# A change to a kernel

A Trainium2 kernel in Tile. Each change is traced through the code before it is run; then its result is given, and at the end why.

## The inputs

From the reference program:

~~~python
D_MODEL = 1024
BATCH = 1
SEQ = 512
DEPTH = 1
N_HEADS = 8
HEAD_DIM = 64
V_DIM = 2 * HEAD_DIM
ROPE_THETA = 10000.0
Q_BLOCK = 128
SSM_GROUP = 16
SSM_GROUPS = 32
SSM_WIDTH = SSM_GROUP * SSM_GROUPS
SSM_STATE = 64
DT_MIN = 0.001
DT_MAX = 0.1
D_FF = 2816
CONV_WIDTH = 3
EPS = 1e-6
QK_COLS = N_HEADS * 2 * HEAD_DIM
V_COLS = N_HEADS * V_DIM
GATE_COLS = 2 * D_MODEL
IN_COLS = 2 * QK_COLS + V_COLS + SSM_WIDTH + GATE_COLS
DEPTH_2 = 4
N_MIXERS = 4
N_CONV_LAYERS = (DEPTH_2 + 3) // 4
N_HGRN_LAYERS = (DEPTH_2 + 2) // 4
N_MLSTM_LAYERS = (DEPTH_2 + 1) // 4
N_SB_LAYERS = DEPTH_2 // 4
FFN_CONV = 3
CONV_WIDTH_2 = 31
HGRN_EXPAND = 128
HGRN_HEADS = D_MODEL // HGRN_EXPAND
HGRN_FDIM = HGRN_HEADS * HGRN_EXPAND
HGRN_VDIM = D_MODEL // HGRN_HEADS
HGRN_CHUNK = 32
MLSTM_INNER = 2 * D_MODEL
MLSTM_HEADS = 4
MLSTM_HDIM = MLSTM_INNER // MLSTM_HEADS
MLSTM_CONV = 4
MLSTM_QKV_BLOCK = 4
MLSTM_CHUNK = 64
SB_HEADS = 16
SB_HDIM = D_MODEL // SB_HEADS
SB_BLOCK = 128
def setup_inputs(seed=0):
    out = dict(first_inputs(seed))
    for name, value in second_inputs(seed + 1).items():
        if name != "x":
            out[name + "_2"] = value
    return out
def setup_inputs(seed=0):
    import zlib
    import numpy as np
    out = dict(_drawn_inputs(seed))
    spreads = {}
    factors = {'norm1_gain': 2.815,
     'q_norm_gain': 4.584,
     'k_norm_gain': 5.821,
     'lambda_q1': 32.119,
     'lambda_k2': 2.94,
     'subln_gain': 5.109,
     'ssm_a_re': 64.0,
     'ssm_a_im': 33.424,
     'ssm_log_dt': 200.0,
     'ssm_b_re': 47.256,
     'ssm_b_im': 47.584,
     'ssm_c_re': 47.488,
     'ssm_c_im': 47.208,
     'b_glu': 8.0,
     'norm2_gain': 3.805,
     'conv_b': 3.812,
     'ffn_conv_b_2': 6.234,
     'cc_b_pw1_2': 61.062,
     'cc_dw_b_2': 29.696,
     'cc_ln_g_2': 22.457,
     'cc_ln_b_2': 52.91,
     'cc_b_pw2_2': 12.086,
     'hg_lb_logits_2': 8.0,
     'hg_norm_g_2': 8.0,
     'ml_conv_b_2': 8.0,
     'ml_w_gates_2': 6.153,
     'ml_norm_g_2': 7.46,
     'ml_skip_2': 8.0}
    for name, (base, spread) in spreads.items():
        noise = np.random.default_rng([zlib.crc32(name.encode()), seed]).standard_normal(out[name].shape)
        drawn = base * np.exp(spread * noise) if base else spread * noise
        out[name] = jnp.asarray(drawn.astype(out[name].dtype))
    for name, factor in factors.items():
        out[name] = (out[name] * factor).astype(out[name].dtype)
    return out
~~~

## The kernel

This version passes the check below. Parts that the changes do not touch are left out, as marked.

~~~python
import math
from contextlib import ExitStack
from itertools import islice
import concourse.bass as bass
import concourse.tile as tile
import numpy as np
from concourse import mybir
F32 = mybir.dt.float32
F32R = mybir.dt.float32r
U8 = mybir.dt.uint8
AF = mybir.ActivationFunctionType
ALU = mybir.AluOpType
AX = mybir.AxisListType.X
PSUM = bass.MemoryType.PSUM
P = 128
T = 512
D = 1024
FF = 2816
DN_ALPHA = 8.0 ** 0.25
LN_EPS = 1e-5
RMS_EPS = 1e-6
NEG = -1e30
NW = 4
NS = 47
NMIX = 10
HOLDS = (0, 0), (0, 0), (0, 8)
ZSILU = 4
# ... lines 28 to 34 stand in the diff
HALF = ((0, 256), (256, 256))
def const_arrays():
    p = np.arange(P)
    cols = {}
    cols["ident"] = np.eye(P)
    cols["s32"] = (p[:, None] % 32 == np.arange(32)[None, :])
    cols["quad"] = (p[:, None] // 4 == np.arange(32)[None, :])
    cols["mask_ts"] = np.where(p[None, :] > p[:, None], NEG, 0.0)
    cols["mask_st"] = np.where(p[:, None] > p[None, :], NEG, 0.0)
    cols["mask_sst"] = np.where(p[:, None] >= p[None, :], NEG, 0.0)
    cols["ntri"] = -1.0 * (p[:, None] >= p[None, :])
    cols["chunk"] = (p[:, None] <= p[None, :]) & (p[:, None] // 32 == p[None, :] // 32)
    cols["next"] = (p[:, None] // 32 + 1 == p[None, :] // 32) & (p[:, None] // 64 == p[None, :] // 64)
    fold = np.zeros((P, 2, 4, 32))
    for m in range(4):
        fold[m, 0, :, m] = fold[8 + m, 0, :, m] = 1.0
        fold[4 + m, 1, :, m] = fold[12 + m, 1, :, m] = 1.0
    cols["fold"] = fold.reshape(P, 256)
    j, i, u = np.meshgrid(p // 32, np.arange(4), np.arange(4), indexing="ij")
    cols["span"] = (1.0 * ((i > j) & (u > j) & (u < i)) - 1.0 * ((i == j) & (u == j))).reshape(P, 16)
    inv = (1.0 / (10000.0 ** (np.arange(0, 64, 2, dtype=np.float32) / np.float32(64)))).astype(np.float32)
    ang = (np.arange(T, dtype=np.float32)[:, None] * inv[None, :]).astype(np.float32)
    c = np.cos(ang.astype(np.float64)).reshape(4, P, 32).transpose(1, 0, 2)
    s = np.sin(ang.astype(np.float64)).reshape(4, P, 32).transpose(1, 0, 2)
    cols["cos"] = c.reshape(P, 128)
    cols["sin"] = s.reshape(P, 128)
    off, where, parts = 0, {}, []
    for n, a in cols.items():
        a = np.asarray(a, np.float32)
        where[n] = (off, a.shape[1])
        off += a.shape[1]
        parts.append(a)
    return np.ascontiguousarray(np.concatenate(parts, 1)), where
class Ring:
    def __init__(self, tiles):
        self.t, self.i = tiles, 0
    def __call__(self):
        t = self.t[self.i % len(self.t)]
        self.i += 1
        return t
class Kern:
    def __init__(self, ctx, tc, a, consts, where):
        self.tc, self.nc, self.a = tc, tc.nc, a
        nc = self.nc
        E = ctx.enter_context
        self.const = E(tc.tile_pool(name="const", bufs=1))
        self.sp = E(tc.tile_pool(name="sp", bufs=NS))
        psum = E(tc.tile_pool(name="psum", bufs=1, space=PSUM))
        self.dram = E(tc.tile_pool(name="dram", bufs=1, space=bass.MemoryType.DRAM))
        self.banks = [psum.tile([P, T], F32, name=f"bank{i}") for i in range(8)]
        self.set_banks(mm=(0, 1, 2, 3), ax=(4, 5, 6, 7))
        keep = lambda n, dt=F32, w=T: self.const.tile([P, w], dt, name=n)
        many = lambda n, c, dt=F32, w=T: Ring([keep(f"{n}{i}", dt, w) for i in range(c)])
        self.raw = many("raw", 2, F32, 2048)
        self.wh, self.wl = many("wh", NW, F32R, 1024), many("wl", NW, F32R, 1024)
        self.rings = {"hf": many("hf", 6), "sq": many("sq", 2), "mix": many("mix", NMIX)}
        for n in ("vs", "qs", "m2", "var", "y0", "nb"):
            self.rings[n] = many(n, 1)
        self.rings["M"], self.rings["lnc"] = many("M", 2, F32, 48), many("lnc", 2, F32, 32)
        self.invx, self.matr = keep("invx", F32, P), keep("matr", F32R, 256)
        self.rings["edge"] = many("edge", 4, F32, 4)
        self.rings["st"] = many("st", 6, F32, 48)
        self.rings["vrow"] = many("vrow", 1)
        self.rings["cld"] = many("cld", 1, F32, 256)
        self.rings["R"] = many("R", 1, F32, 192)
        self.rings["vl"], self.rings["vm"] = many("vl", 2, F32, 256), many("vm", 2, F32, 296)
        mix = self.rings["mix"].t
        self.rings["ffn"], self.rings["am"], self.rings["acc"] = Ring(mix[:6]), Ring(mix[6:9]), Ring(mix[9:])
        self.temps = Ring(self.rings["mix"].t + self.rings["hf"].t)
        self.consts, self.where = consts, where
        n_p = sum(where[k][1] for k in ("ident", "s32", "quad"))
        cst = self.const.tile([P, n_p], F32, name="cst")
        nc.sync.dma_start(out=cst, in_=consts[:, 0:n_p])
        self.c = {k: cst[:, o:o + n] for k, (o, n) in where.items() if o < n_p}
        self.ident = self.c["ident"]
        self.ones = self.const.tile([P, P], F32, name="ones")
        nc.gpsimd.memset(self.ones, 1.0)
        self.inv1024 = self.const.tile([P, P], F32, name="inv1024")
        nc.gpsimd.memset(self.inv1024, 1.0 / 1024)
        self.maskr = None
# ... lines 115 to 119 left out
        self.bank = {k: Ring([self.banks[i] for i in v]) for k, v in names.items()}
# ... lines 121 to 126 left out
    def masks(self):
        if self.maskr is not None:
            return
        self.maskr = self.const.tile([P, 3, P], F32R, name="maskr")
        for i, m in enumerate(("mask_ts", "mask_st", "mask_sst")):
            self.nc.gpsimd.tensor_copy(out=self.maskr[:, i, :], in_=self.cload(m))
        self.identr = self.const.tile([P, P], F32R, name="identr")
        self.nc.gpsimd.tensor_copy(out=self.identr, in_=self.ident)
    def slot(self, name, dt=F32):
        return self.sp.tile([P, T], dt, tag="s", bufs=NS, name=name)
    def tmp(self, name="mix"):
        return self.rings[name]()
# ... lines 139 to 159 left out
    def psa(self):
        return self.bank["ax"]()
    def vecs(self, aps, ring="vm"):
# ... lines 163 to 175 left out
        for b in range(0, total, T):
# ... lines 177 to 184 left out
            ps = self.psa()
# ... lines 186 to 211 left out
        mm = self.nc.tensor.matmul
# ... lines 213 to 215 left out
        mm(out=out, lhsT=wl, rhs=xh, start=False, stop=False)
        return mm(out=out, lhsT=wh, rhs=xl, start=False, stop=stop)
# ... lines 218 to 223 left out
    def feat(self, blk, j, xh, xl, parts=FULL):
        n = sum(b[1] for b in blk)
        res = []
        for o, w in parts:
            ps = self.psm()[:, 0:w]
            c = slice(o, o + w)
# ... lines 230 to 236 left out
    def tok(self, blk, xh, xl):
        _, kt, tiles = blk[0]
        mm = self.nc.tensor.matmul
        for half in range(2):
            ps = self.psm().rearrange("p (t n) -> p t n", n=256)
            for t in range(2):
                tt = slice((2 * half + t) * P, (2 * half + t + 1) * P)
# ... lines 244 to 250 left out
        ps = self.psm()
        for k0, kt, tiles in blk:
# ... lines 253 to 259 left out
    def tok_steps(self, blk, xh, xl, use):
        _, kt, tiles = blk[0]
        mm = self.nc.tensor.matmul
        for half in range(2):
            ps = self.psm().rearrange("p (t n) -> p t n", n=256)
            for t in range(2):
                tt = slice((2 * half + t) * P, (2 * half + t + 1) * P)
# ... lines 267 to 276 left out
        for ps, o, w in parts:
# ... lines 278 to 283 left out
    def stat(self, i, v, q, part):
        nc = self.nc
        mm = nc.tensor.matmul
        o, w = part
        c = slice(o, o + w)
        nc.scalar.activation(out=q[:, c], in_=v[:, c], func=AF.Square)
        if i == self.ntot - 1:
            pm = None
            if self.wmean:
                pm = self.psa()[:, 0:w]
                mm(out=pm, lhsT=self.smat, rhs=self.vs[:, c], start=True, stop=False)
                mm(out=pm, lhsT=self.smat, rhs=v[:, c], start=False, stop=True)
            pe = self.psa()[:, 0:w]
# ... lines 297 to 330 left out
    def ln_scale(self, o, w, X, pool=POOLK):
        nc = self.nc
        c = slice(o, o + w)
# ... lines 334 to 358 left out
    def ln_apply(self, gx, bx, gh, bh, parts=HALF):
        nc = self.nc
        X = self.X
        if gh is not None:
            self.new_h()
        for o, w in parts:
            c = slice(o, o + w)
# ... lines 366 to 389 left out
    def rms_apply(self, g, parts=HALF, log=False):
        nc = self.nc
        self.new_h()
        for o, w in parts:
            c = slice(o, o + w)
# ... lines 395 to 404 left out
    def load_back(self, tiles=range(8)):
# ... lines 406 to 408 left out
    def load_x(self, src, between=None):
# ... lines 410 to 412 left out
        for o, w in HALF:
# ... lines 414 to 422 left out
            c = slice(o, o + w)
            for k in range(8):
                ps = self.psa()
# ... lines 426 to 432 left out
    def store_x(self, dst):
        nc = self.nc
        for t in range(4):
            for h in range(2):
                ps = self.psa()
# ... lines 438 to 446 left out
    def finish(self, dst, g, b):
# ... lines 448 to 455 left out
        xs, sums = {}, self.col([P, 4, 2, 2], "sums")
        def out(t, h):
            ps = self.psa()
# ... lines 459 to 469 left out
            nc.vector.tensor_reduce(out=m, in_=s, axis=AX, op=ALU.add)
# ... lines 471 to 491 left out
    def adaln(self, w, brow):
        nc = self.nc
        R = self.tmp("R")
        for blk in range(12):
# ... lines 496 to 504 left out
            nc.vector.tensor_reduce(out=R[:, blk * 16:(blk + 1) * 16], in_=tr.rearrange("p (b j) -> p b j", j=32),
                                    axis=AX, op=ALU.add)
            yield
        ps = self.psa()
# ... lines 509 to 531 left out
        for ps, o, w in parts:
# ... lines 533 to 558 left out
        ps, o, n = part
# ... lines 560 to 656 left out
        for x, (g, c) in enumerate(gens):
            while done[x] * n < (i + 1) * c:
                next(g, None)
                done[x] += 1
    for g, _ in gens:
        for _ in g:
            pass
def rope_tables(K, gain, name, scale):
    nc = K.nc
    g = K.const.tile([P, 64], F32, tag="gqk", bufs=2, name="g" + name)
    nc.sync.dma_start(out=g, in_=gain.partition_broadcast(P))
    AB = K.slot("AB" + name).rearrange("p (a t i) -> p a t i", a=2, i=64)
    A, B = AB[:, 0], AB[:, 1]
    cs = K.cload("cos", "sin").rearrange("p (a t i) -> p a t i", a=2, i=32)
    cos, sin = cs[:, 0], cs[:, 1]
    nc.gpsimd.tensor_scalar(out=g, in0=g, scalar1=scale, scalar2=None, op0=ALU.mult)
    lo, hi = slice(0, 32), slice(32, 64)
    bc = lambda x: x.unsqueeze(1).to_broadcast([P, 4, 32])
    nc.gpsimd.tensor_tensor(out=A[:, :, lo], in0=cos, in1=bc(g[:, lo]), op=ALU.mult)
    nc.gpsimd.tensor_tensor(out=A[:, :, hi], in0=cos, in1=bc(g[:, hi]), op=ALU.mult)
    nc.gpsimd.tensor_tensor(out=B[:, :, hi], in0=sin, in1=bc(g[:, lo]), op=ALU.mult)
    nc.gpsimd.tensor_scalar(out=g[:, hi], in0=g[:, hi], scalar1=-1.0, scalar2=None, op0=ALU.mult)
    nc.gpsimd.tensor_tensor(out=B[:, :, lo], in0=sin, in1=bc(g[:, hi]), op=ALU.mult)
    return A, B
def qk_heads(K, blk, tabs, name, out):
    nc = K.nc
    A, B = tabs
    rot = []
    for half, ps in enumerate(K.tok(blk, K.Hh, K.Hl)):
        q, m1, m2 = K.tmp("pair"), K.tmp("rot"), K.tmp("pair")
        flat = ps.rearrange("p t n -> p (t n)")
        nc.scalar.activation(out=m2, in_=flat, func=AF.Square)
        nc.scalar.copy(out=q, in_=flat)
        st = K.tmp("st")
        ms, y, z = st[:, 0:8], st[:, 8:16], st[:, 16:24]
        nc.vector.tensor_reduce(out=ms, in_=m2.rearrange("p (a i) -> p a i", i=64), axis=AX, op=ALU.add)
        nc.vector.tensor_scalar(out=ms, in0=ms, scalar1=1.0 / 64, scalar2=RMS_EPS, op0=ALU.mult, op1=ALU.add)
        rs = K.rsqrt2(ms, out=(y, z), log=True)
        q3 = q.rearrange("p (a i) -> p a i", i=64)
        nc.vector.tensor_tensor(out=q3, in0=q3, in1=rs.unsqueeze(2).to_broadcast([P, 8, 64]), op=ALU.mult)
        q4, m14, m24 = (x.rearrange("p (t c i) -> p t c i", t=2, i=64) for x in (q, m1, m2))
        tt = slice(2 * half, 2 * half + 2)
        lo, hi = slice(0, 32), slice(32, 64)
        for dst, src, tab in ((m24[:, :, :, lo], q4[:, :, :, hi], B[:, tt, lo]),
                              (m24[:, :, :, hi], q4[:, :, :, lo], B[:, tt, hi])):
            nc.gpsimd.tensor_tensor(out=dst, in0=src, in1=tab.unsqueeze(2).to_broadcast([P, 2, 4, 32]), op=ALU.mult)
        nc.vector.tensor_tensor(out=m14, in0=q4, in1=A[:, tt, :].unsqueeze(2).to_broadcast([P, 2, 4, 64]),
                                op=ALU.mult)
        nc.vector.tensor_tensor(out=m1, in0=m1, in1=m2, op=ALU.add)
        rot.append(m1)
        yield
    for hh in range(2):
        pT = K.psm()
        for t in range(4):
            r = rot[t // 2][:, (t % 2) * 256 + hh * P:(t % 2) * 256 + (hh + 1) * P]
            nc.tensor.transpose(out=pT[:, t * P:(t + 1) * P], in_=r, identity=K.ident)
        x = K.slot(name + "T")
        nc.scalar.copy(out=x, in_=pT)
        out.append(x)
    yield
def lam_cols(K):
    nc, a = K.nc, K.a
    t = K.col([P, 4, 64], "lam")
    for i, n in enumerate(("lambda_q1", "lambda_k1", "lambda_q2", "lambda_k2")):
        nc.sync.dma_start(out=t[:, i, :], in_=a[n][0].partition_broadcast(P))
    s = K.col([P, 2], "lams")
    for i in range(2):
        nc.vector.tensor_tensor(out=t[:, 2 * i, :], in0=t[:, 2 * i, :], in1=t[:, 2 * i + 1, :], op=ALU.mult)
        nc.vector.tensor_reduce(out=s[:, i:i + 1], in_=t[:, 2 * i, :], axis=AX, op=ALU.add)
    nc.scalar.activation(out=s, in_=s, func=AF.Exp)
    n = K.col([P, 1], "nlam")
    nc.vector.tensor_tensor(out=n, in0=s[:, 1:2], in1=s[:, 0:1], op=ALU.subtract)
    nc.vector.tensor_scalar(out=n, in0=n, scalar1=-0.2, scalar2=None, op0=ALU.add)
    return n
def diff_head(K, q, k, v, nlam, gcol, inv, dst):
    nc = K.nc
    mm = nc.tensor.matmul
    po = K.bank["po"]()
    for t in range(4):
        n = (t + 1) * P
# ... lines 737 to 752 stand in the diff
        nc.vector.tensor_tensor(out=sm[:, 1:2], in0=sm[:, 1:2], in1=nlam, op=ALU.mult)
        nc.scalar.activation(out=pr[0], in_=pr[0], func=AF.Copy, scale=sm[:, 0:1])
        nc.vector.scalar_tensor_tensor(out=pr[0], in0=pr[1], scalar=sm[:, 1:2], in1=pr[0], op0=ALU.mult, op1=ALU.add)
        pT = K.psa()
        for s in range(t + 1):
            nc.tensor.transpose(out=pT[:, s * P:(s + 1) * P], in_=pr[0][:, s * P:(s + 1) * P], identity=K.ident)
        aT = K.tmp("head")
        nc.scalar.copy(out=aT[:, :n], in_=pT[:, :n])
        for s in range(t + 1):
            mm(out=po[:, tt], lhsT=v[:, s, :], rhs=aT[:, s * P:(s + 1) * P], start=s == 0, stop=s == t)
        if t < 3:
            yield
    sq = K.rings["sq"].t[1]
    nc.scalar.activation(out=sq, in_=po, func=AF.Square)
    pm = K.psa()
    mm(out=pm, lhsT=inv, rhs=sq, start=True, stop=True)
    var = K.tmp("var")
    nc.vector.tensor_scalar(out=var, in0=pm, scalar1=RMS_EPS, scalar2=None, op0=ALU.add)
    rs = K.rsqrt2(var, log=True)
    o = K.tmp("out") if dst is not None else K.rings["mix"].t[9]
    nc.vector.scalar_tensor_tensor(out=o, in0=po, scalar=gcol, in1=rs, op0=ALU.mult, op1=ALU.mult)
    if dst is not None:
        nc.sync.dma_start(out=dst, in_=o)
    yield
class SSM:
    def __init__(self, K, are, aim):
        nc, a = K.nc, K.a
        self.K = K
        small = Ring([K.tmp(n) for n in ("hf", "hf", "hf", "hf", "hf", "hf", "vs", "qs", "m2")])
        dtr = K.col([16, 2], "dtr")
        nc.sync.dma_start(out=dtr, in_=a["ssm_log_dt"][0].rearrange("(i g) -> i g", g=2))
        rows = small()[:16, 0:P]
        nc.gpsimd.tensor_copy(out=rows.rearrange("p (g s) -> p g s", g=2),
                              in_=dtr.unsqueeze(2).to_broadcast([16, 2, 64]))
        ps = K.psa()
        nc.tensor.transpose(out=ps[:, 0:16], in_=rows, identity=K.ident[:16, :16])
        dt = K.col([P, 16], "dt")
        nc.scalar.activation(out=dt, in_=ps[:, 0:16], func=AF.Exp)
        tt = lambda o, x, y, op: nc.gpsimd.tensor_tensor(out=o, in0=x, in1=y, op=op)
        new = lambda n: K.col([P, 16], n)
        mag = new("mag")
        tt(mag, are, dt, ALU.mult)
        nc.scalar.activation(out=mag, in_=mag, func=AF.Exp)
        ang = small()[:, 0:144].rearrange("p (w i) -> p w i", i=16)
        tt(ang[:, 0, :], aim, dt, ALU.mult)
        for w in range(1, 9):
            nc.gpsimd.tensor_scalar(out=ang[:, w, :], in0=ang[:, 0, :], scalar1=float(2 ** w), scalar2=None,
                                    op0=ALU.mult)
        n = small()[:, 0:144].rearrange("p (w i) -> p w i", i=16)
        big = 1.5 * 2.0 ** 23
        nc.gpsimd.tensor_scalar(out=n, in0=ang, scalar1=1.0 / (2 * math.pi), scalar2=None, op0=ALU.mult)
        nc.gpsimd.tensor_scalar(out=n, in0=n, scalar1=big, scalar2=None, op0=ALU.add)
        nc.gpsimd.tensor_scalar(out=n, in0=n, scalar1=big, scalar2=None, op0=ALU.subtract)
        c1 = 6.28125
        c2 = float(np.float32(np.round((2 * math.pi - c1) * 2 ** 20) / 2 ** 20))
        c3 = 2 * math.pi - c1 - c2
        for c in (c1, c2, c3):
            nc.vector.scalar_tensor_tensor(out=ang, in0=n, scalar=-c, in1=ang, op0=ALU.mult, op1=ALU.add)
        lim = 3.1415925
        nc.gpsimd.tensor_scalar(out=ang, in0=ang, scalar1=lim, scalar2=-lim, op0=ALU.min, op1=ALU.max)
        tr = K.slot("trig")
        tv = tr[:, 0:288].rearrange("p (a w i) -> p a w i", a=2, i=16)
        self.cw, self.sw = tv[:, 0], tv[:, 1]
        nc.scalar.activation(out=self.sw, in_=ang, func=AF.Sin)
        nc.scalar.activation(out=self.cw, in_=ang, func=AF.Sin, scale=0.5)
        tt(self.cw, self.cw, self.cw, ALU.mult)
        nc.gpsimd.tensor_scalar(out=self.cw, in0=self.cw, scalar1=-2.0, scalar2=1.0, op0=ALU.mult, op1=ALU.add)
        lam = tr[:, 288:448].rearrange("p (x k i) -> p x k i", x=2, i=16)
        lr, li = self.lr, self.li = lam[:, 0], lam[:, 1]
        nc.gpsimd.memset(lr[:, 4, :], 1.0)
        nc.gpsimd.memset(li[:, 4, :], 0.0)
        mk = mag
        for w, k in enumerate((1, 2, 4)):
            if w:
                m2 = new(f"mag{k}")
                tt(m2, mk, mk, ALU.mult)
                mk = m2
            tt(lr[:, 4 - k, :], mk, self.cw[:, w, :], ALU.mult)
            tt(li[:, 4 - k, :], mk, self.sw[:, w, :], ALU.mult)
        self.mag4 = mk
# ... lines 833 to 853 left out
        for nm in ("ssm_b_re", "ssm_b_im"):
            t = small()[:, 0:256].rearrange("p (i c) -> p i c", c=16)
            nc.sync.dma_start(out=t, in_=a[nm][0].rearrange("(i g) s c -> (g s) i c", g=2))
            b.append(t)
        bc = lambda v: v.unsqueeze(2).to_broadcast([P, 16, 16])
        tmp = small()[:, 0:256].rearrange("p (i c) -> p i c", c=16)
# ... lines 860 to 865 left out
        for x, (nm, sg) in enumerate((("ssm_c_re", 1.0), ("ssm_c_im", -1.0))):
            rows = small().rearrange("p (q g s) -> p q g s", q=4, g=2)
            for g in range(2):
                nc.sync.dma_start(out=rows[:, :, g, :], in_=a[nm][0].rearrange("(q j) c s -> (j c) q s", q=4))
            ps = K.psa()
# ... lines 871 to 874 left out
            for g in range(2):
                s = slice(64 * g, 64 * g + 64)
                nc.scalar.activation(out=self.C[s, x], in_=pv[s, :, g, :], func=AF.Copy, scale=sg)
        C = self.c32 = K.slot("c32").rearrange("p (i w) -> p i w", w=32)
        S = self.s32 = K.slot("s32").rearrange("p (i w) -> p i w", w=32)
        nc.gpsimd.memset(C[:, :, 0:1], 1.0)
        nc.gpsimd.memset(S[:, :, 0:1], 0.0)
        tmp = small()[:, 0:256].rearrange("p (i w) -> p i w", w=16)
        for lev in range(5):
            self.double(C, S, slice(0, 16), lev, tmp, nc.gpsimd)
        f = small.t + [K.tmp("vrow"), K.rings["sq"].t[0], K.rings["mix"].t[9]]
        self.work, self.cs, self.rho, self.tmp = f[0:4], f[4:6], f[6], f[7]
# ... lines 887 to 892 left out
        tt = lambda o, x, y, op: eng.tensor_tensor(out=o, in0=x, in1=y, op=op)
# ... lines 894 to 901 left out
    def tables(self, q):
        tiles = slice(4 * q, 4 * q + 4)
        C, S = (x.rearrange("p (j n) -> p j n", n=P) for x in self.cs)
        for o, x in ((C, self.c32), (S, self.s32)):
            self.K.nc.scalar.copy(out=o[:, :, 0:32], in_=x[:, tiles, :])
        tmp = self.tmp[:, 0:256].rearrange("p (j n) -> p j n", n=64)
        for lev in (5, 6):
            self.double(C, S, tiles, lev, tmp, self.K.nc.vector)
    def powers(self, src, q, k0, conj, dst):
        tt = lambda o, x, y, op: self.K.nc.vector.tensor_tensor(out=o, in0=x, in1=y, op=op)
        tiles = slice(4 * q, 4 * q + 4)
# ... lines 913 to 917 left out
        for d, x0, x1, op in ((dst[0], re, im, sub), (dst[1], im, re, add)):
# ... lines 919 to 921 left out
            for g in range(2):
                s = slice(64 * g, 64 * g + 64)
                tt(dv[s, :, :, g, :], t0[s], t1[s], op)
    def prepare(self, q, u):
        K, nc = self.K, self.K.nc
# ... lines 927 to 932 left out
        for x in range(2):
            ps = K.psa()
# ... lines 935 to 939 left out
        for g in range(2):
            s = slice(64 * g, 64 * g + 64)
# ... lines 942 to 944 left out
    def run(self, q, u, dcol):
        K, nc = self.K, self.K.nc
        v = nc.vector
        mm = nc.tensor.matmul
        self.prepare(q, u)
        yield
        part = [slice(j * P, (j + 1) * P) for j in range(4)]
        t, (C, S) = self.work, self.cs
# ... lines 953 to 967 left out
        ps = K.psa()
# ... lines 969 to 993 left out
def first_block(K, steps=None, emit=None):
# ... lines 995 to 1010 left out
    K.rms_apply(n1, log=True)
# ... lines 1012 to 1014 left out
    K.rings["head"], K.rings["out"] = Ring(mix[5:8] + [K.slot("head")]), Ring([mix[8]] + [K.slot("out") for _ in range(2)])
# ... lines 1016 to 1019 left out
    blk.append(K.wblock(w_in, [8], 3328, eng=nc.gpsimd))
    for n in range(4):
        u.append(K.slot("u"))
        for ps, o, w in K.feat(blk[n // 2], n % 2, K.Hh, K.Hl, HALF if n < 2 else FULL):
# ... lines 1024 to 1035 left out
        for half, ps in enumerate(K.tok(bv, K.Hh, K.Hl)):
# ... lines 1037 to 1064 left out
        K.exps.append(nc.scalar.activation(out=x, in_=x, func=AF.Exp, scale=-1.0))
# ... lines 1066 to 1104 left out
    for _ in pair(0, *st):
        pass
    K.masks()
    K.set_banks(mm=(0, 1, 2), y=(3,), po=(4,), ax=(5, 6, 7))
# ... lines 1109 to 1121 left out
    K.set_banks(mm=(0, 1, 2, 3), ax=(4, 5, 6, 7))
# ... lines 1123 to 1158 left out
def conformer(K, w1, b1, dw, dwb, lg, lb, w2, gate):
    nc = K.nc
    mm = nc.tensor.matmul
# ... lines 1162 to 1170 left out
    K.stats_begin(vadd=nc.vector, qadd=nc.vector)
    def conv(j, u, parts, npe):
# ... lines 1173 to 1183 left out
        acc, pc = vs[j], K.psa()
        st = K.stat_tile(acc)
        for o, w in parts:
            e = o + w
            c = slice(o, e)
            at = lambda s: (slice(max(s, o), e), slice(max(s, o) - s, e - s))
# ... lines 1190 to 1203 left out
    for jb in range(4):
# ... lines 1205 to 1207 left out
        def use(i, part):
            ps, o, w = part
            jj = i // 2
            j, c = jb * 2 + jj, slice(o, o + w)
# ... lines 1212 to 1216 left out
        K.feats([(b, jj) for jj in range(2) for b in (bg, ba)], K.Hh, K.Hl, use, jb in (0, 3))
        for jj in range(2):
            j = jb * 2 + jj
            conv(j, us[jj], HALF if j >= 6 else FULL, CONVS[j])
# ... lines 1221 to 1226 left out
    for o, w in HALF:
        c = slice(o, o + w)
# ... lines 1229 to 1233 left out
    K.proj_res(w2, yh, yl, gate, early=True)
def hgrn2(K, w_in, lbl, norm_g, w_out, gate):
# ... lines 1236 to 1239 left out
    nc.vector.tensor_reduce(out=m, in_=lbl.rearrange("p (l j) -> p j l", j=8), axis=AX, op=ALU.max)
# ... lines 1241 to 1244 left out
    nc.vector.tensor_reduce(out=s, in_=e.rearrange("p (l j) -> p j l", j=8), axis=AX, op=ALU.add)
# ... lines 1246 to 1265 left out
    blocks = [slice(n * P, (n + 1) * P) for n in range(4)]
# ... lines 1267 to 1305 left out
    def core(h, q, f, g, v):
# ... lines 1307 to 1333 left out
        for m, (kx, qx) in enumerate(((k2, qq), (kd, qd))):
            ps = K.psa()
            for c in blocks:
                nc.tensor.matmul(out=ps[:, c], lhsT=kx[:, c], rhs=qx[:, c], start=True, stop=True)
            nc.vector.copy_predicated(out=A, mask=keep[:, m, :], data=ps)
# ... lines 1339 to 1345 left out
        ps = K.psa()
# ... lines 1347 to 1355 left out
        pt = K.psa()
# ... lines 1357 to 1361 left out
        pd = K.psa()
        for n in range(3):
            nc.tensor.matmul(out=pd[:, blocks[n]], lhsT=kT[:, blocks[n]], rhs=v[:, n, :], start=True, stop=True)
        S = qq
# ... lines 1366 to 1370 left out
        po = K.psa()
# ... lines 1372 to 1375 left out
        sq, on = kk, kd
        nc.scalar.activation(out=sq, in_=po, func=AF.Square)
        ms, y, z = st[:, 28:32], st[:, 32:36], st[:, 36:40]
        nc.vector.tensor_reduce(out=ms, in_=sq.rearrange("p (n e) -> p n e", e=P), axis=AX, op=ALU.add)
# ... lines 1380 to 1384 left out
        pT = K.psa()
# ... lines 1386 to 1391 left out
    K.set_banks(mm=(0, 1, 2), ax=(3, 4, 5, 6, 7))
    cur = []
    for _ in dense(0, cur):
# ... lines 1395 to 1403 left out
    K.set_banks(mm=(0, 1, 2, 3), ax=(4, 5, 6, 7))
    K.load_back()
    K.proj_res(w_out, oh, ol, gate)
def mlstm(K, w_up, cw, cb, w4, wg, bg, ng, skip, w_down, gate):
# ... lines 1408 to 1414 left out
    def setup():
# ... lines 1416 to 1419 left out
        for x in range(3):
# ... lines 1421 to 1428 left out
            nc.vector.tensor_reduce(out=g, in_=t.rearrange("p (j o m) -> p j m o", o=4, m=8), axis=AX, op=ALU.add)
# ... lines 1430 to 1450 left out
    K.set_banks(mm=(0, 1, 2, 3), ax=(4, 5, 6))
# ... lines 1452 to 1454 left out
    for jb in range(0, 8, 2):
        tiles = [(blk, jj) for blk in (K.wblock(w_up, [8], (jb + i) * 256) for i in range(2)) for jj in range(2)]
# ... lines 1457 to 1464 left out
        for j in range(jb * 2, jb * 2 + 4):
# ... lines 1466 to 1477 left out
            pv = K.psa()
            for t in range(4):
                c = slice(t * P, (t + 1) * P)
# ... lines 1481 to 1484 left out
    K.set_banks(mm=(0, 1, 2, 3), ax=(4, 5, 6))
# ... lines 1486 to 1509 left out
    for _ in range(ZEARLY):
# ... lines 1511 to 1514 left out
    for x, r in enumerate((gi, gf)):
        pr = K.psa()
        nc.tensor.matmul(out=pr, lhsT=fold[:16, x, :], rhs=graw[:16, :], start=True, stop=True)
        nc.scalar.activation(out=r, in_=pr, func=AF.Identity, bias=bgc[:, x:x + 1])
# ... lines 1519 to 1535 left out
    nc.vector.tensor_reduce(out=off, in_=os, axis=AX, op=ALU.add)
    nc.vector.tensor_tensor(out=bl, in0=bl, in1=m, op=ALU.subtract)
    for j in range(4):
        c = slice(j * P, (j + 1) * P)
        nc.vector.tensor_scalar(out=av[:, c], in0=av[:, c], scalar1=tot[:, j:j + 1], scalar2=None, op0=ALU.add)
        nc.vector.tensor_scalar(out=D[:, c], in0=bl[:, c], scalar1=off[:, j:j + 1], scalar2=None, op0=ALU.add)
    pA = K.psa()
# ... lines 1543 to 1552 left out
    mm = nc.tensor.matmul
# ... lines 1554 to 1559 left out
    def core(h, out):
        E = []
        xcs = out["xc"] = [load(xd[h * 4 + dd], rxc) for dd in range(4)]
        for j in range(4):
# ... lines 1564 to 1567 left out
            mm(out=pd[:, o:o + P], lhsT=K.identr, rhs=K.maskr[:, 1, :], start=False, stop=True)
# ... lines 1569 to 1572 left out
        S = [K.psa() for _ in range(4)]
# ... lines 1574 to 1609 left out
        mm(out=pmb, lhsT=K.ident[0:4, h:h + 1].to_broadcast([4, P]), rhs=m[0:4, :], start=True, stop=True)
# ... lines 1611 to 1618 left out
        K.stats_begin(4, mat=inv)
        for dd in range(4):
            vh, vl = rv(), rv()
            K.split(load(vd[h * 4 + dd], rvt), vh, vl)
            pn = K.psa()
# ... lines 1624 to 1632 left out
        for o, w in parts:
            pmean, pe2 = K.st[o]
            c = slice(o, o + w)
# ... lines 1636 to 1642 left out
    def post(h, src):
        rh, rl = ([rr() for _ in range(4)] for _ in range(2))
        for o, w in HALF if h == 3 else FULL:
            c = slice(o, o + w)
# ... lines 1647 to 1669 left out
        K.set_banks(mm=(0, 1, 2, 3), ax=(4, 5, 6, 7))
# ... lines 1671 to 1677 left out
    K.set_banks(mm=(0, 1), pq=(2, 3), ax=(4, 5, 6, 7))
# ... lines 1679 to 1685 left out
        K.mark = nxt["S"]
        for _ in islice(p, a):
            pass
        K.mark = None
        for _ in c:
            pass
        K.mark = nxt["mm"]
        for _ in p:
            pass
        K.mark = None
        cur = nxt
    for _ in post(3, cur):
        pass
def stick(K, w_qkv, w_out, gate):
    nc = K.nc
    mm = nc.tensor.matmul
# ... lines 1702 to 1731 left out
    def head(i, hd, qh, ql, kh, kl):
        vh, vl = V[i // 2][i % 2]
        po = K.bank["po"]()
        r = slice(hd * 64, hd * 64 + 64)
        s0, s1, s2, s3, s4 = (rsp() for _ in range(5))
        sp = [(s0, s1), (s2[:, 0:384], s3[:, 0:384]), (s4[:, 0:256], s4[:, 256:512]), (s2[:, 384:512], s3[:, 384:512])]
        for t in range(3, -1, -1):
            o = t * P
            Z = K.psa()
# ... lines 1741 to 1755 left out
            mm(out=Z[:, o:o + P], lhsT=K.identr, rhs=K.maskr[:, 2, :], start=False, stop=True, skip_group_check=True)
# ... lines 1757 to 1770 left out
    def heads(i, *qk):
        for hd in range(2):
            yield from head(i, hd, *qk)
# ... lines 1774 to 1779 left out
        K.order(nc.sync.dma_start(out=t, in_=od[i]))
# ... lines 1781 to 1793 left out
    K.set_banks(mm=(0, 1, 2), po=(3,), ax=(4, 5, 6, 7))
# ... lines 1795 to 1797 left out
    for _ in dense(0, cur):
# ... lines 1799 to 1811 left out
    K.set_banks(mm=(0, 1), po=(2, 3), ax=(4, 5, 6, 7))
    weave((head(7, 0, *cur), 4), (head(7, 1, *cur), 4), (first_tiles(), 12))
# ... lines 1814 to 1819 left out
    K.set_banks(mm=(0, 1, 2, 3), ax=(4, 5, 6, 7))
# ... lines 1821 to 1823 left out
    K.stats_begin(vadd=nc.vector)
# ... lines 1825 to 1835 left out
    for n in range(4, 8):
        part4(n, banks[n - 4], slice(o0, o0 + n0), range(7))
    for n in range(4):
        ps = K.psa()
        for x, (wh, wl) in enumerate(w67):
            c = slice(n * P, (n + 1) * P)
            K.mm3(ps, wh[:, c], wl[:, c], oh[6 + x], ol[6 + x], x == 0, x == 1)
        done(n, (ps, 0, T))
    for n in range(4, 8):
        part4(n, banks[n - 4], slice(o0, o0 + n0), (7,))
        done(n, (banks[n - 4], o0, n0))
    for n in range(4, 8):
        ps = K.psm()[:, 0:n1]
        part4(n, ps, slice(o1, o1 + n1), range(8))
        done(n, (ps, o1, n1))
def second_block(K, first=0, last=3, src=None, dst=None):
# ... lines 1852 to 1877 left out
    def enter(k):
# ... lines 1879 to 1891 left out
        K.set_h(k, slice(0, T), hf)
# ... lines 1893 to 1899 left out
        for _ in steps:
# ... lines 1901 to 1932 left out
    second_block(K, src=lambda steps, emit: first_block(K, steps, emit), dst=out[0])
# ... lines 1934 to 1952 left out
~~~

## The check

Each version is built for the chip and then run in the instruction-level simulator with its race detector on. The run must end, and the outputs must be finite and agree with the reference within bounds. A version can fail by a data race, a semaphore race, a deadlock, NaN or inf, wrong values, a read of memory that it has not written, or a refusal by the build. The simulator fills memory that was never written with NaN and refuses most reads of bytes that still belong to an earlier tile. Tile gives a tile its slot at its first write; tiles of one tag take their slots in the order in which the code first writes them, while other ready work may be reordered; a deadlock over slots is found when the kernel is built.

## Change 1, to the kernel above

~~~diff
--- before.py
+++ after.py
@@ -28,7 +28,7 @@
 ZEARLY = 20
 POOLK = (3, 6)
 SIG = 5
-CONVS = (8,) * 5 + (12,) * 3
+CONVS = (10,) * 5 + (14,) * 3
 GSTEPS = (6, 2, 2, 6)
 RSTEPS = (4, 6, 6)
 FULL = ((0, 512),)
@@ -737,16 +737,19 @@
         tt = slice(t * P, n)
         st = K.tmp("st")
         nm, sm = st[:, 0:2], st[:, 2:4]
+        r = [slice(c * 64, c * 64 + 64) for c in range(2)]
         if t < 2:
-            ps, pr = K.psa(), K.tmp("head")
-            ps, pr = [ps[:, 0:n], ps[:, n:2 * n]], [pr[:, 0:n], pr[:, n:2 * n]]
+            pr = K.tmp("head")
+            pr = [pr[:, 0:n], pr[:, n:2 * n]]
         else:
-            ps, pr = [K.psa()[:, 0:n] for _ in range(2)], [K.tmp("head")[:, 0:n] for _ in range(2)]
+            pr = [K.tmp("head")[:, 0:n] for _ in range(2)]
+        ps = [K.psa()[:, 0:n] for _ in range(2)]
         for c in range(2):
-            r = slice(c * 64, c * 64 + 64)
-            mm(out=ps[c], lhsT=q[r, tt], rhs=k[r, :n], start=True, stop=False)
+            mm(out=ps[c], lhsT=q[r[c], tt], rhs=k[r[c], :n], start=True, stop=False)
+        for c in range(2):
             mm(out=ps[c][:, tt], lhsT=K.identr, rhs=K.maskr[:, 0, :], start=False, stop=True)
             nc.vector.tensor_reduce(out=nm[:, c:c + 1], in_=ps[c], axis=AX, op=ALU.max, negate=True)
+        for c in range(2):
             nc.scalar.activation(out=pr[c], in_=ps[c], func=AF.Exp, bias=nm[:, c:c + 1],
                                  accum_out=sm[:, c:c + 1])
         nc.vector.reciprocal(out=sm, in_=sm)
~~~

### Trace

1. The diff, hunk by hunk.
 - Hunk 1: `CONVS` goes from `(8,)*5 + (12,)*3` to `(10,)*5 + (14,)*3`. It reaches `conv(j, us[jj], ..., CONVS[j])` as `npe`, so it affects the conformer, with its accumulator `vs[j]` and the bank `pc = K.psa()`.
 - Hunk 2a, `diff_head`: a list `r` of two partition slices, 0:64 and 64:128, is made ahead of the loops.
 - Hunk 2b: for `t < 2`, `pr` is still one "head" tile cut in two, but `ps` becomes two banks in place of two halves of one. For `t >= 2` the counts stay the same.
 - Hunk 2c: the single loop over `c` becomes three: both score matmuls, then both mask matmuls with their maxima, then both exponentials.

2. Hunk 2a, indices. `r[0]` is 0:64 and `r[1]` is 64:128, the values the old `r` took. `q[r[c], tt]` has 64 partitions and 128 columns; `k[r[c], :n]` has 64 partitions and n columns. Both operands of one matmul start at the same partition. No later printed line of the function uses `r` as a slice; the transposes use `r`-free indices. The comprehension variable `c` does not leak, and each loop rebinds its own `c`. This closes.

3. Shapes by hand.
 - t=0: n=128, tt=0:128, `pr` = columns 0:128 and 128:256, each `ps[c]` = columns 0:128 of its own bank.
 - t=1: n=256, tt=128:256, `pr` = 0:256 and 256:512 of a 512-wide tile.
 - t=2: n=384, tt=256:384, two "head" tiles.
 - t=3: n=512, tt=384:512, where one bank of 512 fp32 is full.
 `ps[c][:, tt]` therefore always lies in the last 128 columns of `ps[c]`. Each exponential writes n columns from n columns. Nothing goes out of bounds.

4. Does the split of the accumulation break a sum? For t=1 the order is: scores c=0 with `start=True` into bank A, scores c=1 with `start=True` into bank B, mask c=0 with `start=False` into A, mask c=1 into B. The Trainium skill's PSUM page says that a first matmul clears the bits of its whole 2 KiB bank over the quadrants written, and that two groups open in one bank and quadrant cannot both do so. If both groups were still in one bank, as `ps[:, 0:n]` and `ps[:, n:2*n]`, the second start would clear the bits of the first, and the mask would overwrite its scores. The line `ps = [K.psa()[:, 0:n] for _ in range(2)]` takes the groups to consecutive entries of the ring, so each clear touches only its own bank. With `ax=(5, 6, 7)` consecutive entries always differ, the pair 7, 5 included.

5. Row tiles. The two score matmuls now follow each other with 64-row operands at partitions 0 and 64, which may overlap in the array. The same PSUM page says different row tiles must not access one bank together. They go to different banks, by the line quoted in step 4. The mask matmul with `K.identr` uses all 128 rows and comes after both. The TensorE page states that matmuls start and complete in program order, so a mask accumulates after its scores. This suspicion closes.

6. The bank ring in one step of `diff_head`. The order of takes is two for `ps`, then `pT = K.psa()`. With three banks and a start at 5: scores 5 and 6, transposes 7. The exponentials read 5 and 6, the transposes write 7, and `aT` is copied from 7. No entry is repeated inside the step, and there is no yield between these lines. For t=1 the takes go on from wherever the shared ring then stands; the new writes of 5 follow the t=0 exponential's read, which Tile orders because each bank is one tracked tile. The tail takes `pm` from the next entry. `po` is its own bank 4. No slot is allocated here, since `self.banks` are made once, so no slot cycle can arise from taking banks more often.

7. Could another generator hold an `ax` bank across a yield while a head step goes round the ring? A t<2 step formerly took two of three entries and now takes all three. A holder that survived such a step would now find its bank overwritten. Steps t=2 and t=3 already took three before, so a holder across those was never safe. `SSM.run` has `ps = K.psa()`, but the lines after it are left out, as are those that interleave it with the heads. Nothing printed shows an `ax` bank kept over a yield beside the heads; a residual risk remains.

8. Engine dependencies of the new order. The max of c=0 into `nm[:, 0:1]` precedes its exponential in code, and the exponential has `bias=nm[:, c:c + 1]`; VectorE writes and ScalarE reads, so Tile supplies the wait. `sm[:, 0:1]` and `sm[:, 1:2]` are both written by `accum_out` before `nc.vector.reciprocal(out=sm, in_=sm)`. `st` is taken once per t, as before, and `pr` keeps its number of "head" takes, so neither ring advances differently. VectorE reading bank B while ScalarE reads bank A raises no collision, since the banks differ; a read against a matmul in one bank is serialized by Tile's bank dependencies. Each reduction and each activation has one PSUM input, which is legal.

9. Values of the softmax. The max is taken after the mask, for each `c` separately, and the exponential uses the same bank. The first 128·t columns keep the scores alone and the last 128 get scores plus mask. The arithmetic is the old arithmetic.

10. Hunk 1. `CONVS` has 5 + 3 = 8 entries, and `j = jb * 2 + jj` runs 0..7. The first trip, j=0, gets 10; a middle one, j=4, gets 10; j=5 to 7 get 14. The kernel has `CONV_WIDTH_2 = 31` taps, so 31 − 10 = 21 and 31 − 14 = 17 remain if the count divides taps between engines, both positive. The old counts 8 and 12 and the new 10 and 14 are all even. `pc` is one bank of 512 fp32 whichever count is used, and more matmuls accumulating into it do not widen it. The lines that build the tap matrices and use `npe` are left out, so whether they hold a fixed number of columns or round more coarsely cannot be read.

11. Weighing. On the printed lines nothing fails. The riskiest new access is the second `start=True` matmul before the first group has closed; it is closed by `ps = [K.psa()[:, 0:n] for _ in range(2)]`, which separates the banks. What stays open are two unseen places: the tap loop under 14, and a possible bank held over a yield beside a t<2 step; either would most likely show as wrong values. The forecast is a pass.

Verdict before the run: it passes the check (chance of passing: 80 in 100).

### Result

The version passed the check. It also gave the right result on a Trainium2 chip.

## Why change 1 passed

A near version failed with a data race:

~~~text
PsumBankConflict: PSUM bank conflict (core 0): PE WRITE(bank5_71) and the earlier PE WRITE(bank5_71) both use PSUM bank 5, partitions 0-31, and nothing orders them: the earlier instruction is PE instruction #510 and engine PE is only synchronized with PE instructions through #500. PSUM collision: two Tensor Engine matmuls from different row tiles (stationary operands at SBUF partitions 0 and 64, tiling mode 64x128) write the same PSUM bank quadrant (partitions 0-127 and 0-127) without ordering. The PE array runs different row tiles of one tiling mode concurrently; on trn2 this is NRT error 1004 (PSUM_COLLISION) at 4 or more fp32 columns per matmul and silently wrong sums at 1-2 columns.
[cut]
~~~

From that version to this one:

~~~diff
--- before.py
+++ after.py
@@ -739,20 +739,15 @@
         nm, sm = st[:, 0:2], st[:, 2:4]
         r = [slice(c * 64, c * 64 + 64) for c in range(2)]
-        mask = dict(lhsT=K.identr, rhs=K.maskr[:, 0, :], start=False, stop=True)
         if t < 2:
-            ps, pr = K.psa()[:, 0:2 * n], K.tmp("head")
-            both = ps.rearrange("p (c n) -> p c n", c=2)
-            ps, pr = [both[:, c, :] for c in range(2)], [pr[:, 0:n], pr[:, n:2 * n]]
-            for c in range(2):
-                mm(out=ps[c], lhsT=q[r[c], tt], rhs=k[r[c], :n], start=True, stop=False)
-                mm(out=ps[c][:, tt], **mask)
-            nc.vector.tensor_reduce(out=nm, in_=both, axis=AX, op=ALU.max, negate=True)
+            pr = K.tmp("head")
+            pr = [pr[:, 0:n], pr[:, n:2 * n]]
         else:
-            ps, pr = [K.psa()[:, 0:n] for _ in range(2)], [K.tmp("head")[:, 0:n] for _ in range(2)]
-            for c in range(2):
-                mm(out=ps[c], lhsT=q[r[c], tt], rhs=k[r[c], :n], start=True, stop=False)
-            for c in range(2):
-                mm(out=ps[c][:, tt], **mask)
-                nc.vector.tensor_reduce(out=nm[:, c:c + 1], in_=ps[c], axis=AX, op=ALU.max, negate=True)
+            pr = [K.tmp("head")[:, 0:n] for _ in range(2)]
+        ps = [K.psa()[:, 0:n] for _ in range(2)]
+        for c in range(2):
+            mm(out=ps[c], lhsT=q[r[c], tt], rhs=k[r[c], :n], start=True, stop=False)
+        for c in range(2):
+            mm(out=ps[c][:, tt], lhsT=K.identr, rhs=K.maskr[:, 0, :], start=False, stop=True)
+            nc.vector.tensor_reduce(out=nm[:, c:c + 1], in_=ps[c], axis=AX, op=ALU.max, negate=True)
         for c in range(2):
             nc.scalar.activation(out=pr[c], in_=ps[c], func=AF.Exp, bias=nm[:, c:c + 1],
~~~

The place most likely to break was the pair of score matmuls for `t < 2`: `q[r[c], tt]` starts at partition 0, then 64, so they are different row tiles. The deciding rule is in the Trainium skill's PSUM page and in the message: different row tiles may not write one PSUM bank unordered. `ps = [K.psa()[:, 0:n] for _ in range(2)]` gives each its own bank, and reuse of a bank follows its exponential's read.

The near version took one bank, `K.psa()[:, 0:2 * n]`, for both, and moved the maximum after both groups: `nc.vector.tensor_reduce(out=nm, in_=both, ...)`. The message reports PE writes in bank 5 from stationary partitions 0 and 64, mode 64x128, with nothing ordering them; likely the two scores of one `t < 2` step, since it names no lines. The mask matmul issued between them supplied no order that the checker accepted.

The kernel before the change also shared the bank, but its `tensor_reduce` for c=0 stood before the c=1 scores. VectorE's read waited for the first group, and Tile made the next write to that bank wait for that read. That protection is gone in the near version; separate banks replace it here.

The trace in hindsight. The forecast was right. Step 5 decided it: row tiles at partitions 0 and 64, kept apart by two banks. Step 4's `has_written` danger is also real for the new order, but the near version finished each group before the next started, so its failure was the row-tile one alone. Step 11 ranked the `has_written` risk first, though step 5 had the risk that a run has shown. Step 6 holds: two `ps` takes plus `pT` make three entries per `t`, and reuse follows the exponential's read. Steps 7 and 10 rested on left-out lines (`SSM.run`, the tap loop); the pass settles both for this version.

To carry over. When matmuls of one tiling mode whose stationary operands start at different partitions write the same PSUM bank quadrant, find the other engine's access that orders them before moving it; otherwise order them with a wait or an explicit drain, or give each row tile its own bank.
